# A change to a kernel

A Trainium2 kernel in raw Bass. Each change is traced through the code before it is run; then its result is given, and at the end why.

## The inputs

From the reference program:

~~~python
D_MODEL = 2048
BATCH = 1
SEQ = 256
DEPTH = 2
DEC_BATCH = 8
DEC_SEQ = 8
PAST_LEN = 2048
PAGE_SIZE = 128
N_A_LAYERS = DEPTH // 2
N_B_LAYERS = DEPTH - N_A_LAYERS
HEAD_SIZE_A = 64
N_HEADS_A = D_MODEL // HEAD_SIZE_A
D_DECAY_LORA = max(32, int(round(1.8 * math.sqrt(D_MODEL) / 32)) * 32)
D_AAA_LORA = max(32, int(round(1.8 * math.sqrt(D_MODEL) / 32)) * 32)
HEAD_DIM_B = 128
N_HEADS_B = D_MODEL // HEAD_DIM_B
Q_BLOCK = 128
RMS_EPS = 1e-6
LNX_EPS = 64e-5
kernel_name = "rwkv7_yoco_stickbreaking_step"
_drawn_inputs = setup_inputs
def setup_inputs(seed: int = 0) -> dict:
    key = jax.random.key(seed)
    ks = jax.random.split(key, 32)
    f32 = jnp.float32
    D = D_MODEL
    nrm = lambda i, shape: jax.random.normal(ks[i], shape, f32)
    n_pages = PAST_LEN // PAGE_SIZE
    n_used = DEC_BATCH * n_pages
    n_pool = n_used + max(1, n_used // 4)
    page_table = jax.random.permutation(ks[6], n_pool)[:n_used].reshape(DEC_BATCH, n_pages).astype(jnp.int32)
    return {
        "x_prompt": nrm(0, (BATCH, SEQ, D)),
        "x_sample": nrm(1, (DEC_BATCH, DEC_SEQ, D)),
        "state_shift": nrm(2, (N_A_LAYERS, DEC_BATCH, D)),
        "state_wkv": 0.1 * nrm(3, (N_A_LAYERS, DEC_BATCH, N_HEADS_A, HEAD_SIZE_A, HEAD_SIZE_A)),
        "cache_k": nrm(4, (n_pool, PAGE_SIZE, N_HEADS_B, HEAD_DIM_B)),
        "cache_v": nrm(5, (n_pool, PAGE_SIZE, N_HEADS_B, HEAD_DIM_B)),
        "page_table": page_table,
        "a_norm": 1.0 + 0.02 * nrm(7, (N_A_LAYERS, D)),
        "a_mu": jax.random.uniform(ks[8], (N_A_LAYERS, 6, D), f32),
        "a_w_rkvg": nrm(9, (N_A_LAYERS, 4, D, D)) * D ** -0.5,
        "a_w0": jax.random.uniform(ks[10], (N_A_LAYERS, D), f32, minval=-3.0, maxval=1.0),
        "a_w1": nrm(11, (N_A_LAYERS, D, D_DECAY_LORA)) * D ** -0.5,
        "a_w2": nrm(12, (N_A_LAYERS, D_DECAY_LORA, D)) * 0.1 * D_DECAY_LORA ** -0.5,
        "a_a0": 0.1 * nrm(13, (N_A_LAYERS, D)),
        "a_a1": nrm(14, (N_A_LAYERS, D, D_AAA_LORA)) * D ** -0.5,
        "a_a2": nrm(15, (N_A_LAYERS, D_AAA_LORA, D)) * 0.1 * D_AAA_LORA ** -0.5,
        "a_k_k": 0.85 + 0.05 * nrm(16, (N_A_LAYERS, D)),
        "a_k_a": 1.0 + 0.05 * nrm(17, (N_A_LAYERS, D)),
        "a_r_k": 0.1 * nrm(18, (N_A_LAYERS, N_HEADS_A, HEAD_SIZE_A)),
        "a_lnx_g": 1.0 + 0.02 * nrm(19, (N_A_LAYERS, D)),
        "a_lnx_b": 0.02 * nrm(20, (N_A_LAYERS, D)),
        "a_w_o": nrm(21, (N_A_LAYERS, D, D)) * D ** -0.5,
        "kv_norm": 1.0 + 0.02 * nrm(22, (D,)),
        "w_kv": nrm(23, (D, 2 * D)) * D ** -0.5,
        "b_norm": 1.0 + 0.02 * nrm(24, (N_B_LAYERS, D)),
        "b_w_qg": nrm(25, (N_B_LAYERS, D, 2 * D)) * D ** -0.5,
        "b_logit_bias": jax.random.uniform(ks[28], (N_B_LAYERS, N_HEADS_B), f32, minval=-10.0, maxval=-4.0),
        "b_w_o": nrm(26, (N_B_LAYERS, D, D)) * D ** -0.5,
        "final_norm": 1.0 + 0.02 * nrm(27, (D,)),
    }
def setup_inputs(seed=0):
    import zlib
    import numpy as np
    out = dict(_drawn_inputs(seed))
    spreads = {}
    factors = {'a_w1': 5.793,
     'a_w2': 5.987,
     'a_k_k': 3.556,
     'a_lnx_g': 6.903,
     'a_lnx_b': 6.741,
     'kv_norm': 2.827,
     'b_norm': 8.0,
     'final_norm': 2.828}
    for name, (base, spread) in spreads.items():
        noise = np.random.default_rng([zlib.crc32(name.encode()), seed]).standard_normal(out[name].shape)
        drawn = base * np.exp(spread * noise) if base else spread * noise
        out[name] = __import__('jax').numpy.asarray(drawn.astype(out[name].dtype))
    for name, factor in factors.items():
        out[name] = (out[name] * factor).astype(out[name].dtype)
    return out
~~~

## The kernel

This version passes the check below. Parts that the changes do not touch are left out, as marked.

~~~python
import math
from contextlib import ExitStack
import concourse.bass as bass
from concourse import mybir
F32 = mybir.dt.float32
F32R = mybir.dt.float32r
I32 = mybir.dt.int32
ALU = mybir.AluOpType
ACT = mybir.ActivationFunctionType
P = 128
D = 2048
NM = D // P
SEQ, NB, TS = 256, 8, 8
TOK = SEQ + NB * TS
LORA = 96
NHB, DH = 16, 128
# ... lines 17 to 23 left out
VECS = ["a_norm", "kv_norm", "b_norm", "final_norm", "mu0", "mu1", "mu2", "mu3", "mu4", "mu5",
        "w0", "a0", "k_k", "k_a", "r_k", "lnx_g", "lnx_b"]
VEC = {n: i for i, n in enumerate(VECS)}
PROJ = ["r", "k", "v", "g", "wo", "q", "kk", "kv", "g2", "bo"]
# ... lines 28 to 34 stand in the diff
LEAD = 4
class Core:
    pass
def weight_buffers(nc, ctx, c_):
    def sb(name, shape):
        return ctx.enter_context(nc.sbuf_tensor(c_.name(name), shape, F32))
    c_.sig = sb("sig", [P, 4, TOK])
    c_.xtmp = sb("xtmp", [P, 2, 4, TOK])
    c_.rs = sb("rs", [P, TOK])
def x_buffers(nc, ctx, c_):
    c_.xhi = ctx.enter_context(nc.sbuf_tensor(c_.name("xhi"), [P, NM, TOK], F32R))
    c_.xlo = ctx.enter_context(nc.sbuf_tensor(c_.name("xlo"), [P, NM, TOK], F32R))
def weight_chunk(c_, n, grp, q):
    group = c_.W[n] if isinstance(grp, int) else c_.W[n][bass.ds(grp, 1)].rearrange("o q p k n -> (o q) p k n")
    return (group[grp] if isinstance(grp, int) else group)[q]
def load_group(c_, sp, n, grp, prior):
    for q in range(4):
        if prior is not None:
            sp.wait_ge(c_.wlo_ready, 4 * prior + q + 1)
        sp.dma_start(c_.wraw[:, q], weight_chunk(c_, n, grp, q)).then_inc(c_.w_in[q], 16)
def store_group(c_, sp, n, grp, g_all, spilled):
    sp.wait_ge(c_.evacuated, 4 * g_all + 4 + LEAD)
    dst = c_.spill[SP_I[PROJ[n]]].rearrange("m p t -> p m t")[:, bass.ds(4 * grp, 4), :]
    sp.dma_start(dst, c_.stage[:]).then_inc(c_.stored, 16)
def sp_projection(c_, sp, n, nxt, first_store, groups=4):
# ... lines 60 to 72 left out
def pe_projection(c_, pe, n, x_base, groups=4):
    with pe.Fori(0, groups) as grp:
        g_all = grp + 4 * n
        for q in range(4):
            s = q % 2
            pe.wait_ge(c_.wlo_ready, 4 * g_all + q + 1)
            pe.wait_ge(c_.x_ready, x_base + q + 1)
            for m in range(4):
                if q == 0:
                    pe.wait_ge(c_.evacuated, 4 * g_all + m - 3 + LEAD)
# ... lines 83 to 99 left out
def act_split(c_, act, g_all, q):
    act.wait_ge(c_.w_in[q], 16 * g_all + 16)
# ... lines 102 to 109 left out
    act.activation(c_.whi[:, q % 2], c_.wraw[:, q], ACT.Copy).then_inc(c_.whi_ready, 1)
def dve_split(c_, dve, g_all, q):
    dve.wait_ge(c_.whi_ready, 4 * g_all + q + 1)
    dve.tensor_tensor(c_.wlo[:, q % 2], c_.wraw[:, q], c_.whi[:, q % 2],
                      ALU.subtract).then_inc(c_.wlo_ready, 1)
def act_gate(c_, act, n, g_all, tiles=range(4)):
    if n is None or PROJ[n] not in GATED:
        return
    for m in tiles:
        act.wait_ge(c_.bank_full, 4 * g_all + m + 1)
        act.wait_ge(c_.evacuated, 4 * g_all + m - 3 + LEAD)
        act.activation(c_.sig[:, m], c_.psP[:, m, 0:TOK], ACT.Sigmoid).then_inc(c_.sig_ready, 1)
def dve_evacuate(c_, dve, n, g_all, grp, tiles=range(4), banks=None):
# ... lines 123 to 125 left out
    for m in tiles:
        dve.wait_ge(c_.bank_full, 4 * g_all + m + 1)
        ps = (c_.psP if banks is None else banks)[:, m, 0:TOK]
        if name in RESIDUAL:
            r = c_.resT[:, bass.ds(4 * grp + m, 1), :].rearrange("p a t -> p (a t)")
            dve.tensor_tensor(r, ps, r, ALU.add).then_inc(c_.evacuated, 1)
# ... lines 132 to 156 left out
def act_projection(c_, act, n, prev, roll=None, rolled=None, groups=4, begun=False):
# ... lines 158 to 182 left out
def dve_projection(c_, dve, n, prev, roll=None, rolled=None, source=None, source_now=None, groups=4, begun=False):
# ... lines 184 to 214 left out
        self.sem, self.names, self.n, self.seen = sem, {x: i for i, x in enumerate(names)}, len(names), 0
# ... lines 216 to 225 left out
        self.sem, self.seen = sem, 0
# ... lines 227 to 237 left out
HS = 64
# ... lines 239 to 255 left out
def steps_of(stage, engine, late=None):
# ... lines 257 to 259 left out
    while any(place is not None for place, _ in ahead):
# ... lines 261 to 284 left out
def products_of_chunk(c_, pe, q, m, k, half=None, banks=None):
# ... lines 286 to 295 left out
        self.stage, self.n = stage, n
# ... lines 297 to 316 left out
def mask_buffers(nc, ctx, c_):
    def sb(name, shape):
        return ctx.enter_context(nc.sbuf_tensor("rw_" + name, shape, F32))
    c_.masks = ctx.enter_context(nc.semaphore("rw_masks"))
    c_.blk, c_.blkm, c_.I2 = sb("blk", [P, P]), sb("blkm", [P, P]), sb("I2", [P, HS])
    c_.m8 = sb("m8", [P, L])
    c_.mSI, c_.m3 = sb("mSI", [P, 2, L]), sb("m3", [P, 3, L])
    c_.mFI = sb("mFI", [P, 2, L])
    c_.side = sb("side", [P, 2])
    c_.keep, c_.mJ = sb("keep", [P, TOK]), sb("mJ", [P, NB // 2])
# ... lines 327 to 381 left out
    c_.n_masks = n[0]
# ... lines 383 to 403 left out
def opening_and_mixing(nc, c_, a):
    with ExitStack() as ctx:
        def sb(name, shape, dt=F32):
            return ctx.enter_context(nc.sbuf_tensor(name, shape, dt))
        def sem(name):
            return ctx.enter_context(nc.semaphore(name))
# ... lines 410 to 597 left out
        def _(act):
# ... lines 599 to 643 left out
            def ups():
                for k in range(UPS):
# ... lines 646 to 652 left out
                    act.activation(c_.sig[:, k % 4], psN[:, k % 2, 0:TOK], ACT.Sigmoid,
                                   bias=c_.vec[:, v:v + 1]).then_inc(up_out, 1)
# ... lines 655 to 755 left out
def recurrence(nc, c_, a):
    with ExitStack() as ctx:
        def sem(name):
            return ctx.enter_context(nc.semaphore("rw_" + name))
        def sb(name, shape):
            return ctx.enter_context(nc.sbuf_tensor("rw_" + name, shape, F32))
        F, Q, R = (Stage(nc, ctx, x) for x in "FPR")
        masks, blk, blkm, I2, keep = c_.masks, c_.blk, c_.blkm, c_.I2, c_.keep
        stage = c_.stage
# ... lines 765 to 769 left out
        cs, pm, pi, kk, sq, rn, k2, rk, ka = (sb(x, [P, TOK]) for x in
# ... lines 771 to 788 left out
        psP = c_.psP
# ... lines 790 to 968 left out
        def _(act):
# ... lines 970 to 972 left out
            def front(t, late):
                for name in steps_of("F", "a", late):
# ... lines 975 to 1000 left out
                    elif name == "ka1":
                        loaded(act, "a", t)
                        F.a.done(act.activation(k2[:], ins["a"][:], ACT.Identity, scale=scalar("k_a", t),
                                                bias=less_ka[:, t:t + 1]), name)
# ... lines 1005 to 1025 left out
            def run(t, late):
                if t == 0 and not late:
                    act.wait_ge(c_.stored, g_stored)
                for name in steps_of("R", "a", late):
# ... lines 1030 to 1051 left out
                    elif name == "lnv":
                        R.t.wait(act, "var", t)
                        R.a.done(act.activation(rstd, psR[:, banks_r.of("var"), 0:TOK], ACT.Ln,
                                                bias=c_.consts[:, 1:2]), name)
# ... lines 1056 to 1058 left out
                    elif name == "ong":
                        R.v.wait(act, "on", t)
                        R.a.done(act.activation(OT[t % 2], OT[t % 2], ACT.Identity, scale=scalar("lnx_g", t),
                                                bias=scalar("lnx_b", t)), name)
# ... lines 1063 to 1257 left out
        def _(pe):
# ... lines 1259 to 1428 left out
            def beside(slot):
                if slot == 0:
                    for q in range(4):
                        for m in range(4):
                            yield (4 * q + m) / 16
                            if m == 0:
                                pe.wait_ge(c_.wlo_ready, 4 * LAST_G + q + 1)
                            if q == 0:
                                pe.wait_ge(c_.evacuated, 4 * LAST_G + m - 3 + LEAD)
# ... lines 1438 to 1443 left out
                elif slot in (TILES + 1, TILES + 2):
# ... lines 1445 to 1452 left out
                    for n in which:
                        q, m, k = n // 16, n // 4 % 4, n % 4
                        yield woven[n]
                        if n == 0:
                            Q.v.wait(pe, steps_of("P", "v", 0)[-1], TILES - 1)
                            Q.a.wait(pe, "XB", TILES - 1)
                            R.v.wait(pe, "xl", 3 * QC - 1)
                        if n % 16 == 0:
                            pe.wait_ge(c_.wlo_ready, 4 * FIRST_WO + q + 1)
# ... lines 1462 to 1465 left out
WO, QP, KP, VP, G2, BO = (PB[x] for x in ("wo", "q", "kk", "kv", "g2", "bo"))
GW0 = 4 * WO
NT = 16 * (BO - WO + 1)
MASKED = -1e30
ZW = P + SEQ
KB = 2
NBLK = NPAGE // KB
# ... lines 1473 to 1479 stand in the diff
AT_BIAS = AT_SETS + SHARING
# ... lines 1481 to 1493 stand in the diff
NEWS, NEWLY = HEADS + 26.0, 13.5
BLOCK, BLOCK_WITH_HEADS = 13.4, 10.8
CATCHING_UP = 8.0
BLOCKS = (HEADS - SAMPLE) / BLOCK
ENDING = HEADS + BLOCK_WITH_HEADS * (NK + 1.8 - BLOCKS)
def chunk_time(i):
    if i < FIRST_SHARED:
        return CHUNK * i
    if i < first_chunk(BO):
        return WINDOW + SHARED * (i - FIRST_SHARED)
# ... lines 1504 to 1509 stand in the diff
        return max(block_time(NK - 1, 0.95), head_time(NHB - 1, 2.95))
    if i == first + 1:
        return block_time(NK - 1, 1.45)
    return chunk_time(i - 1) + 0.2
def low_time(i):
    if i == first_chunk(BO) + 1:
        return combine_time(NB - 1) + 2.5
    return split_time(i) + (1.2 if i == first_chunk(BO) else 2.4)
def load_time(i):
    first = first_chunk(BO)
    if i == first:
# ... lines 1521 to 1527 stand in the diff
    return evacuation_time(15, 3) + 3.2 + 0.8 * (m % 4)
def evacuation_time(i, m):
# ... lines 1530 to 1533 left out
def head_time(h, part=0.0):
    return HEADS + HEAD * (h + part)
# ... lines 1536 to 1539 left out
def once_or_twice(u):
    return u + 1 + min(u + 1, SHARING)
def loads_of(k):
    return 32 * (k // 2 + 1 + min(k // 2 + 1, SHARING * NBLK // 2))
def combine_time(b):
    return max(sample_ended(b), new_time(b, 1.0)) + 1.0
def in_weights_place(nc):
    with ExitStack() as place:
# ... lines 1548 to 1566 stand in the diff
            return ctx.enter_context(nc.sbuf_tensor("at_" + name, shape, dt))
        def sem(name):
            return ctx.enter_context(nc.semaphore("at_" + name))
        kraw, vraw = sb("kraw", [P, KRING, KB, NHB, PAGE]), sb("vraw", [P, VRING, D])
        stage, xtmp, rs = sb("stage", [P, 4, TOK]), sb("xtmp", [P, 4, TOK]), sb("rs", [P, TOK])
        qS, gS, oNS = sb("qS", [P, NHB, NEW]), sb("gS", [P, NHB, NEW]), sb("oNS", [P, 2, NHB, NEW])
        oN, oS = oNS[:, 0], oNS[:, 1]
# ... lines 1574 to 1586 stand in the diff
        pn_z, pn_turn, pn_fin, pn_er = psE[:, 0:NEW], psE[0:NEW, 64:192], psE[:, 192:320], psE[:, 320:448]
        k_in, v_in = [sem(f"k_in{j}") for j in range(2)], [sem(f"v_in{j}") for j in range(2)]
        pt_in, fixed_in, late_in, made = sem("pt_in"), sem("fixed_in"), sem("late_in"), sem("made")
# ... lines 1590 to 1595 left out
        rc_ready, arg_ready, att_ready = (sem(x) for x in ("rc", "arg", "att"))
        att_turned, st_ready, laned = sem("att_turned"), sem("st"), sem("laned")
        o_copied, final_summed, final_out = sem("o_copied"), sem("final_summed"), sem("final_out")
        c_scaled, c_added, c_hi, c_low = (sem(x) for x in ("c_scaled", "c_added", "c_hi", "c_low"))
        n_q, n_vturned, n_vnew = sem("n_q"), sem("n_vturned"), sem("n_vnew")
# ... lines 1601 to 1607 stand in the diff
        p_abs, p_exp, p_ln, p_vn, p_att, p_attT = (sem(x) for x in ("p_abs", "p_exp", "p_ln", "p_vn", "p_att", "p_attT"))
        p_hi, p_low = sem("p_hi"), sem("p_low")
        y_scaled, y_normed, y_stored = (sem(x) for x in ("y_scaled", "y_normed", "y_stored"))
        acc, sq = xtmp[:, 0], [xtmp[:, 1 + j] for j in range(3)]
        all_split = 4 * (GW0 + 20)
# ... lines 1613 to 1619 stand in the diff
            return c_.consts[:, 4 + i:5 + i]
        def by_head(x):
            return x.rearrange("p (h q) -> p h q", q=TS)
# ... lines 1623 to 1641 left out
        def gate_home(grp):
            return xtmp if grp == 2 else stage
        def gate_of(h):
            return G[h % GRING][:] if h < 8 else gate_home(h // 4)[:, h % 4, 0:SEQ]
        block = ctx.enter_context(nc.Block())
# ... lines 1647 to 1664 stand in the diff
                u = k // NBLK
                if u >= SHARING:
                    src = a["cache_k"][bass.ds(page(u, k, pg), 1), :, :, :].rearrange("o d h s -> (o d) h s")
                    sp.dma_start(kraw[:, k % KRING, pg], src).then_inc(k_in[k % 2], 16)
                    return
                for b in range(SHARING):
                    src = a["cache_k"][bass.ds(page(b, k, pg), 1), :, 8 * u:8 * u + 8, :].rearrange("o d h s -> (o d) h s")
                    sp.dma_start(kraw[:, k % KRING, b, 8 * pg:8 * pg + 8], src).then_inc(k_in[k % 2], 16)
            def load_value(k, pg):
# ... lines 1674 to 1680 left out
                if i > EXTRA:
                    sp.wait_ge(valued, i - VRING + (i >= EXTRA + 4))
# ... lines 1683 to 1693 left out
            def pages():
# ... lines 1695 to 1700 left out
                keys = [(block_time(k - KRING, 0.4) + 0.1 * pg, load_key, k, pg)
                        for k in range(KRING, NK) for pg in range(KB)]
                values = [(block_time(freed // KB, 1.6 + 0.2 * (freed % KB)), load_value, i // KB, i % KB)
                          for i in range(VRING + 1, KB * (NK - 1)) for freed in (i - VRING - (i < EXTRA + 4),)]
                values += [(block_time(NK - 2, 0.45 + 0.1 * pg), load_value, NK - 1, pg) for pg in range(KB)]
                for t, load, k, pg in sorted(keys + values, key=lambda x: x[0]):
# ... lines 1707 to 1746 stand in the diff
                sp.wait_ge(y_normed, m1 // 4 + 3)
                sp.dma_start(a["o_y"][:, m0:m1], c_.resT[:, m0:m1]).then_inc(y_stored, 16)
# ... lines 1749 to 1751 left out
        def _(pool):
            pool.memset(qp[:], 0.0).then_inc(made, 1)
            def squares(n, j):
                for m in range(12):
                    yield evacuation_time(first_chunk(n) + 4 * (m // 4) + 3, m % 4) + 2.0
                    pool.wait_ge(c_.evacuated, 4 * 4 * n + m + 1 + LEAD)
# ... lines 1758 to 1777 left out
            def news():
                yield HEADS - 1.0
                pool.wait_ge(c_.bank_full, heads_from)
                pool.memset(qn[:], 0.0).then_inc(made, 1)
                pool.wait_ge(made, 2)
                for b in range(NB):
# ... lines 1784 to 1786 left out
                    pool.tensor_copy(padded(qn[:, b % 2]), by_group(b)).then_inc(n_q, 1)
            def heads():
                for h in range(NHB):
# ... lines 1790 to 1795 stand in the diff
                    pool.tensor_tensor(zadd[:], mask, bias[:, h:h + 1].to_broadcast([P, ZW]), ALU.add).then_inc(p_zadd, 1)
            side_by_side(squares(WO, 0), queries(), news(), heads(), squares(BO, 1))
        @block.scalar
        def _(act):
            act.preload_act_table_set("natural_log_exp_and_others")
            def splits():
                for i in range(4, NT):
                    yield split_time(i)
                    n, grp, q, g_all = parts(i)
                    act.wait_ge(c_.w_in[q], 16 * g_all + 16)
# ... lines 1806 to 1812 stand in the diff
                    for m in range(4):
                        yield evacuation_time(i, m)
# ... lines 1815 to 1821 left out
                        act.activation(gate, psP[:, m, 0:TOK], ACT.Exp, scale=-1.0).then_inc(sig_exp, 1)
                        act.wait_ge(sig_exp, k + 1)
                        act.activation(gate, gate, ACT.Ln, bias=c_.ones[:, 0:1]).then_inc(sig_ln, 1)
                        act.wait_ge(sig_ln, k + 1)
                        act.activation(gate, gate, ACT.Exp, scale=-1.0).then_inc(sig_ready, 1)
            def norm(n, j):
                last = first_chunk(n) + 15
                for m in range(12, NM):
                    yield evacuation_time(last, m % 4) + 0.6
                    act.wait_ge(c_.evacuated, 4 * 4 * n + m + 1 + LEAD)
# ... lines 1832 to 1836 left out
                act.activation(rs[:], psM[:, 0:TOK], ACT.Ln, bias=c_.consts[:, 0:1], scale=1.0 / D).then_inc(c_.ln_ready, 1)
                act.wait_ge(c_.ln_ready, j + 2)
                act.activation(rs[:], rs[:], ACT.Exp, scale=-0.5).then_inc(c_.rs_ready, 1)
                if j:
                    act.wait_ge(c_.rs_ready, 3)
                    for i in range(4):
                        act.activation(xtmp[:, i], rs[:], ACT.Copy).then_inc(c_.rs_ready, 1)
            def unscaled():
                v = VEC["b_norm"] * NM
                for m in range(NM):
                    yield unscaled_time(m)
                    act.wait_ge(c_.evacuated, 4 * 4 * WO + m + 1 + LEAD)
                    wait_chunk_used(c_, act, 4 * QP - 1, m // 4)
                    act.activation(c_.xhi[:, m], c_.resT[:, m], ACT.Copy, scale=c_.vec[:, v + m:v + m + 1]).then_inc(un_hi, 1)
            def operands():
                for j in range(20, 28):
# ... lines 1853 to 1856 left out
                    act.activation(quarter(c_.xhi, q), xtmp[:], ACT.Copy).then_inc(c_.xhi_ready, 1)
            def sample():
                for k in range(NK):
# ... lines 1860 to 1869 left out
                    act.activation(w_, w_, ACT.Ln, bias=c_.ones[:, 0:1]).then_inc(ln_ready, 1)
# ... lines 1871 to 1873 left out
            def turned():
                for k in range(NK):
# ... lines 1876 to 1879 left out
                    act.activation(st[:, k % 2].rearrange("p t r -> p (t r)"), psT[:, 0:BK], ACT.Copy).then_inc(st_ready, 1)
            def combined():
                for b in range(NB):
                    yield combine_time(b) + 1.0
                    act.wait_ge(c_added, b + 1)
                    act.activation(of_sequence(c_.xhi, SEQ // TS + b), of_sequence(oS, b), ACT.Copy).then_inc(c_hi, 1)
            def news():
                yield HEADS + 4.0
                act.wait_ge(c_.evacuated, 4 * (4 * KP + 4) + LEAD)
                act.wait_ge(c_.wlo_ready, all_split)
                act.activation(kN[:], oN, ACT.Copy).then_inc(kn_ready, 1)
                yield NEWS - 3.0
                act.wait_ge(n_vturned, 1)
                act.activation(vnew[:, 0:D // 4], psP[0:NEW, 2], ACT.Copy).then_inc(n_vnew, 1)
                act.activation(vnew[:, D // 4:D // 2], psP[0:NEW, 3], ACT.Copy).then_inc(n_vnew, 1)
                act.wait_ge(n_vturned, 2)
                act.activation(vnew[:, D // 2:3 * D // 4], psP[0:NEW, 2], ACT.Copy).then_inc(n_vnew, 1)
                act.activation(vnew[:, 3 * D // 4:D], psP[0:NEW, 3], ACT.Copy).then_inc(n_vnew, 1)
                for b in range(NB):
                    yield new_time(b, 0.15)
                    Nv.wait(act, "z", b)
                    if b:
                        Na.wait(act, "er", b - 1)
# ... lines 1903 to 1918 left out
            def heads():
                for h in range(NHB):
# ... lines 1921 to 1924 left out
                    act.activation(vn[h % 3][:].rearrange("p t d -> p (t d)"), psB[:, 0:SEQ], ACT.Copy).then_inc(p_vn, 1)
# ... lines 1926 to 1929 left out
                    act.activation(wp[:], zp[h % 3][:], ACT.Abs).then_inc(p_abs, 1)
                    act.wait_ge(p_abs, h + 1)
                    act.activation(wp[:], wp[:], ACT.Exp, scale=-1.0).then_inc(p_exp, 1)
                    act.wait_ge(p_exp, h + 1)
                    act.activation(wp[:], wp[:], ACT.Ln, bias=c_.ones[:, 0:1]).then_inc(p_ln, 1)
            def heads_weights():
                for h in range(NHB):
                    yield head_time(h, 1.2)
                    act.wait_ge(p_arg, h + 1)
                    act.activation(zp[h % 3][:], zp[h % 3][:], ACT.Exp).then_inc(p_att, 1)
# ... lines 1940 to 1943 left out
                    act.activation(attT[:], psA[:, 0:ZW], ACT.Copy).then_inc(p_attT, 1)
            def heads_out():
                for h in range(NHB):
                    yield head_time(h, 2.5)
                    act.wait_ge(p_y, h + 1)
                    act.activation(c_.xhi[:, h, 0:SEQ], yp[h % 2][:], ACT.Copy).then_inc(p_hi, 1)
            def ending():
                for m in range(NM):
# ... lines 1952 to 1957 left out
                    v = VEC["final_norm"] * NM + m
                    act.activation(c_.resT[:, m], c_.resT[:, m], ACT.Copy, scale=c_.vec[:, v:v + 1]).then_inc(y_scaled, 1)
            side_by_side(splits(), gates(), norm(WO, 0), unscaled(), operands(), sample(), turned(), combined(), news(), heads(),
                         heads_weights(), heads_out(), norm(BO, 1), ending())
        @block.vector
        def _(dve):
            def splits():
                for i in range(4, NT):
# ... lines 1966 to 1972 stand in the diff
                    name = PROJ[n]
                    for m in range(4):
                        yield evacuation_time(i, m) + (1.6 if name == "g2" else 0.0)
                        dve.wait_ge(c_.bank_full, 4 * g_all + m + 1)
                        ps, k = psP[:, m, 0:TOK], 4 * grp + m
                        if name in RESIDUAL:
                            dve.tensor_tensor(c_.resT[:, k], ps, c_.resT[:, k], ALU.add).then_inc(c_.evacuated, 1)
                            continue
# ... lines 1981 to 1985 left out
                        if name == "g2":
                            dve.wait_ge(sig_ready, k + 1)
                            gate = gate_home(grp)[:, m]
                            dve.tensor_tensor(gate, ps, gate, ALU.mult).then_inc(c_.evacuated, 1)
                            dve.wait_ge(c_.evacuated, 4 * g_all + m + 1 + LEAD)
                            dve.tensor_copy(gS[:, k], gate[:, SEQ:TOK]).then_inc(gs_ready, 1)
                            continue
                        if name == "kk":
# ... lines 1994 to 2004 stand in the diff
                for m in range(12, NM):
                    yield evacuation_time(last, m % 4) + 1.1
# ... lines 2007 to 2025 left out
            def operands():
                for j in range(20, 28):
# ... lines 2028 to 2034 left out
                    dve.tensor_tensor(quarter(c_.xlo, q), xtmp[:], quarter(c_.xhi, q), ALU.subtract).then_inc(c_.x_ready, 1)
            def sample():
                for k in range(NK):
# ... lines 2038 to 2040 left out
                    if k == 0:
                        dve.wait_ge(fixed_in, 16)
# ... lines 2043 to 2054 left out
                    dve.tensor_tensor(z_, z_, w_, ALU.subtract).then_inc(arg_ready, 1)
# ... lines 2056 to 2074 left out
            def combined():
                for b in range(NB):
                    yield combine_time(b)
                    o = of_sequence(oS, b)
                    dve.wait_ge(final_out, once_or_twice(max(b, SHARING - 1)))
# ... lines 2080 to 2085 left out
                    dve.tensor_tensor(of_sequence(c_.xlo, SEQ // TS + b), o, of_sequence(c_.xhi, SEQ // TS + b),
                                      ALU.subtract).then_inc(c_low, 1)
            def news():
                for b in range(NB):
                    yield new_time(b, 0.1)
                    Nt.wait(dve, "scored", b)
                    if b == 0:
                        dve.wait_ge(late_in, 16)
# ... lines 2094 to 2173 left out
        def _(pe):
# ... lines 2175 to 2252 left out
            def news():
                yield NEWS - 5.0
                pe.wait_ge(vs_in, 16)
                pe.wait_ge(c_.evacuated, banks_free)
# ... lines 2257 to 2262 left out
                for b in range(NB):
# ... lines 2264 to 2282 left out
                    for g in range(4):
                        last = pe.matmul(psF[32 * g:32 * g + 32, :], st_n[:, 32 * g:32 * g + 32],
                                         vnew[:, 512 * g:512 * g + 512], start=True, stop=True)
                    Nt.done(last, "valued")
                    Na.wait(pe, "er", b)
                    Nt.done(pe.matmul(pn_er, er[:], c_.ident[:], start=True, stop=True), "spread")
                    yield new_time(b, 0.78)
                    Nv.wait(pe, "l3", b)
                    Nt.done(pe.transpose(pn_fin, osn[:], c_.ident[:]), "picked")
            def heads():
# ... lines 2293 to 2299 stand in the diff
                    if h:
# ... lines 2301 to 2308 stand in the diff
                        pe.wait_ge(p_vn, h)
                    if h >= 2:
                        pe.wait_ge(p_y, h - 1)
                    for t in range(2):
                        last = pe.transpose(psB[:, t * P:(t + 1) * P], V[j][:, t * P:(t + 1) * P], c_.ident[:])
                    last.then_inc(p_vturned, 1)
            def heads_values():
                for h in range(NHB):
                    yield head_time(h, 1.6)
                    pe.wait_ge(p_att, h + 1)
                    pe.wait_ge(p_z, min(h + 2, NHB))
# ... lines 2320 to 2324 left out
                    pe.wait_ge(p_attT, h + 1)
                    pe.wait_ge(p_vn, min(h + 2, NHB))
                    pe.matmul(psB[:, 0:P], v[:, 0], attT[:, 0:P], start=True, stop=True)
                    pe.matmul(psB[:, P:SEQ], v[:, 0], attT[:, P:2 * P], start=True, stop=False)
                    pe.matmul(psB[:, P:SEQ], v[:, 1], attT[:, 2 * P:ZW], start=False, stop=True).then_inc(p_valued, 1)
            side_by_side(projections(), norm(WO, 0), sample(), turns(), news(), heads(), heads_values(), norm(BO, 1))
def program(nc, a):
    c_ = Core()
    with ExitStack() as ctx:
        def sb(name, shape, dt=F32):
            return ctx.enter_context(nc.sbuf_tensor(name, shape, dt))
        def sem(name):
            return ctx.enter_context(nc.semaphore(name))
# ... lines 2338 to 2341 left out
            used.add(x)
            return x
# ... lines 2344 to 2353 stand in the diff
        c_.in_weights_place = in_weights_place(nc)
        c_.wraw = sb("wraw", [P, 4, QC, GW])
        c_.whi = sb("whi", [P, 2, QC, GW], F32R)
        c_.wlo = sb("wlo", [P, 2, QC, GW], F32R)
        c_.psP = ctx.enter_context(nc.psum_tensor("psP", [P, 4, 512], F32))
        c_.wlo_ready = sem("wlo_ready")
        c_.whi_ready = sem("whi_ready")
        c_.evacuated = sem("evacuated")
        c_.stored = sem("stored")
        c_.bank_full = sem("bank_full")
        c_.chunk_used = sem("chunk_used")
        c_.sig_ready = sem("sig_ready")
        c_.xtmp_ready = sem("xtmp_ready")
        c_.xhi_ready = sem("xhi_ready")
        c_.x_ready = sem("x_ready")
        c_.ln_ready = sem("ln_ready")
        c_.rs_ready = sem("rs_ready")
        c_.w_in = [sem(f"w_in{q}") for q in range(4)]
        with ExitStack() as cm:
            mask_buffers(nc, cm, c_)
            c_.stage = cm.enter_context(nc.sbuf_tensor("stage_a", [P, 4, TOK], F32))
# ... lines 2375 to 2377 left out
                c_.delta = ch.enter_context(nc.sbuf_tensor("delta", [P, NM, TOK], F32))
                opening_and_mixing(nc, c_, a)
# ... lines 2380 to 2386 stand in the diff
    for x in ("w0", "a0", "k_k", "k_a", "lnx_g", "lnx_b"):
        rows[x] = inputs["a_" + x][0]
# ... lines 2389 to 2397 left out
def laid_out(inputs):
# ... lines 2399 to 2410 left out
    bias, q, key = inputs["b_logit_bias"][0], np.arange(P), np.arange(SEQ)
# ... lines 2412 to 2425 left out
def kernel(**inputs):
# ... lines 2427 to 2431 left out
    for name, value in laid_out(inputs).items():
        arrays["in_" + name] = np.ascontiguousarray(value)
        a[name] = nc.dram_tensor("in_" + name, arrays["in_" + name].shape,
                                 mybir.dt.from_np(arrays["in_" + name].dtype), kind="ExternalInput").ap()
    for name, shape in OUTS:
        a[name] = nc.dram_tensor(name, shape, F32, kind="ExternalOutput").ap()
    program(nc, a)
# ... lines 2439 to 2445 stand in the diff
    return (np.ascontiguousarray(y[None, :SEQ]), np.ascontiguousarray(y[SEQ:].reshape(NB, TS, D)), np.ascontiguousarray(shift[NB:].reshape(1, 1, D)), np.ascontiguousarray(wkv_p),
            np.ascontiguousarray(k[:SEQ].reshape(1, SEQ, NHB, DH)), np.ascontiguousarray(v[:SEQ].reshape(1, SEQ, NHB, DH)),
            np.ascontiguousarray(shift[:NB].reshape(1, NB, D)), np.ascontiguousarray(wkv_s),
            np.ascontiguousarray(k[SEQ:].reshape(NB, TS, NHB, DH)), np.ascontiguousarray(v[SEQ:].reshape(NB, TS, NHB, DH)))
~~~

## The check

Each version is built for the chip and then run in the instruction-level simulator with its race detector on. The run must end, and the outputs must be finite and agree with the reference within bounds. A version can fail by a data race, a semaphore race, a deadlock, NaN or inf, wrong values, a read of memory that it has not written, or a refusal by the build. The simulator fills memory that was never written with NaN and refuses most reads of bytes that still belong to an earlier tile.

## Change 1, to the kernel above

~~~diff
--- before.py
+++ after.py
@@ -28,7 +28,8 @@
 PB = {n: i for i, n in enumerate(PROJ)}
 GATED = ("g", "g2")
 RESIDUAL = ("wo", "bo")
-SPILL = [n for n in PROJ if n not in RESIDUAL] + ["s", "a"]
+SPILL = [n for n in PROJ if n not in RESIDUAL and n != "q"] + ["s", "a"]
+BY_PARTITION = ("kk", "kv", "g2")
 SP_I = {n: i for i, n in enumerate(SPILL)}
 QC = 4
 GW = 512
@@ -1473,7 +1474,7 @@
 BK = KB * PAGE
 NEW = NB * TS
 NK = NB * NBLK
-KRING, VRING, HRING, GRING = 2, 3, 4, 6
+KRING, VRING, HRING, GRING = 2, 3, 3, 3
 EXTRA = VRING
 SHARING = 2
 AT_BIASQ, AT_LANES, AT_SETS = 0, 1, 5
@@ -1481,13 +1482,14 @@
 AT_MASK = AT_BIAS + NHB
 AT_NEW = AT_MASK + ZW
 AT_COLS = AT_NEW + 2 * NEW - TS
-AT_LATE = AT_COLS - AT_BIAS
+AT_LATE = AT_COLS - AT_MASK
 def first_chunk(n):
     return 16 * (n - WO)
 def parts(i):
     return WO + i // 16, i % 16 // 4, i % 4, GW0 + i // 4
 CHUNK, SHARED = 7.0, 11.8
 FIRST_SHARED = 24
+RAW_PAIR = 20
 WINDOW = FIRST_SHARED * CHUNK
 SAMPLE = WINDOW + 5.0
 HEADS, HEAD = WINDOW + (first_chunk(BO) - FIRST_SHARED) * SHARED + 4.0, 8.7
@@ -1504,6 +1506,10 @@
     return ENDING + CHUNK * (i - first_chunk(BO))
 def chunk_span(i):
     return SHARED if FIRST_SHARED <= i < first_chunk(BO) else CHUNK
+def raw_buffer(i):
+    return i % (4 if i < RAW_PAIR or i >= first_chunk(BO) else 2)
+def raw_before(i):
+    return i - (4 if i < RAW_PAIR + 2 else 2)
 def split_time(i):
     first = first_chunk(BO)
     if i == first:
@@ -1521,7 +1527,7 @@
         return max(block_time(NK - KRING - 1, 0.7), new_time(NB, 0.3), head_time(NHB - 1, 0.6))
     if first < i < first + 4:
         return block_time(NK - 2, 1.7) + 0.1 * (i - first)
-    return low_time(i - 4) + 2.6 + 0.01 * (i % 4)
+    return low_time(raw_before(i)) + 2.6 + 0.01 * (i % 4)
 def unscaled_time(m):
     if m < 12:
         return chunk_time(13 + m // 4) + 0.8 + 1.2 * (m % 4)
@@ -1548,19 +1554,20 @@
         def sb(name, shape):
             return place.enter_context(nc.sbuf_tensor("at_" + name, shape, F32))
         kN, vS = sb("kN", [P, NHB, NEW]), sb("vS", [P, NHB, NEW])
+        K, V = ([sb(f"p_{x}{j}", [P, SEQ]) for j in range(HRING)] for x in "kv")
+        late = sb("late", [P, AT_LATE])
+        sb("pad", [P, QC * GW - 2 * NHB * NEW + QC * GW - 2 * HRING * SEQ - AT_LATE])
+        qP = sb("p_q", [P, NHB, SEQ])
         vnew = sb("vnew", [NEW, D])
-        Q, K, V = ([sb(f"p_{x}{j}", [P, SEQ]) for j in range(HRING)] for x in "qkv")
-        late = sb("late", [P, AT_LATE])
         z_n, w_n = sb("z_new", [P, NEW]), sb("w_new", [P, NEW])
-        sb("pad", [P, 2 * QC * GW - 3 * HRING * SEQ - AT_LATE - 2 * NEW])
         qn, st_n = sb("qn", [P, 2, 4, 160]), sb("st_new", [NEW, P])
         er, osn = sb("er", [P, P]), sb("o_new", [P, DH])
         zp = [sb(f"p_z{j}", [P, ZW]) for j in range(3)]
         G = [sb(f"p_g{j}", [P, SEQ]) for j in range(GRING)]
-        zadd, wp, rp, attT = (sb("p_" + x, [P, ZW]) for x in ("zadd", "w", "rc", "attT"))
+        zadd, wp, rp = (sb("p_" + x, [P, ZW]) for x in ("zadd", "w", "rc"))
         vn = [sb(f"p_vn{j}", [P, 2, P]) for j in range(3)]
         yp = [sb(f"p_y{j}", [P, SEQ]) for j in range(2)]
-    return kN, vS, vnew, Q, K, V, late, z_n, w_n, qn, st_n, er, osn, zp, G, zadd, wp, rp, attT, vn, yp
+    return kN, vS, vnew, qP, K, V, late, z_n, w_n, qn, st_n, er, osn, zp, G, zadd, wp, rp, vn, yp
 def trunk(nc, c_, a):
     with ExitStack() as ctx:
         def sb(name, shape, dt=F32):
@@ -1574,13 +1581,14 @@
         qp = sb("qp", [P, 2, 4, 160])
         z, w = (sb(x, [P, 2, BK]) for x in ("z", "w"))
         st, osb = sb("st", [P, 2, KB, P]), sb("osb", [P, DH])
+        attT = sb("p_attT", [P, ZW])
         pt = sb("pt", [1, NB * NPAGE], I32)
         biasQ = c_.consts[:, 3:4]
         bias_of = [c_.consts[:, 8 + u:9 + u] for u in range(SHARING)] + [biasQ] * (NB - SHARING)
-        kN, vS, vnew, Q, K, V, late, z_n, w_n, qn, st_n, er, osn, zp, G, zadd, wp, rp, attT, vn, yp = c_.in_weights_place
+        kN, vS, vnew, qP, K, V, late, z_n, w_n, qn, st_n, er, osn, zp, G, zadd, wp, rp, vn, yp = c_.in_weights_place
         wraw, whi, wlo, psP = c_.wraw, c_.whi, c_.wlo, c_.psP
-        bias, mask, new_mask = (late[:, x - AT_BIAS:y - AT_BIAS] for x, y in
-                                ((AT_BIAS, AT_MASK), (AT_MASK, AT_NEW), (AT_NEW, AT_COLS)))
+        bias = c_.consts[:, 8 + SHARING:8 + SHARING + NHB]
+        mask, new_mask = (late[:, x - AT_MASK:y - AT_MASK] for x, y in ((AT_MASK, AT_NEW), (AT_NEW, AT_COLS)))
         psO, psS, psT, psM = (ctx.enter_context(nc.psum_tensor("at_ps" + x, [P, 512], F32)) for x in "OSTM")
         ps_fin = psM[:, 0:P]
         psA, psB, psE, psF = (psP[:, j] for j in range(4))
@@ -1601,7 +1609,7 @@
         Nt, Na, Nv = (Marks(sem("new_" + x), names.split()) for x, names in
                        (("t", "scored turned valued spread picked"), ("a", "abs exp ln att er st"),
                         ("v", "z sp rc arg l0 l1 l2 l3 o gate")))
-        p_q_in, p_k_in, p_v_in = ([sem(f"p_{x}_in{j}") for j in range(HRING)] for x in "qkv")
+        p_k_in, p_v_in = ([sem(f"p_{x}_in{j}") for j in range(HRING)] for x in "kv")
         p_g_in = [sem(f"p_g_in{j}") for j in range(GRING)]
         p_scored, p_vturned, p_turned, p_valued = (sem(x) for x in ("p_scored", "p_vturned", "p_turned", "p_valued"))
         p_zadd, p_z, p_sp, p_rc, p_arg, p_y = (sem(x) for x in ("p_zadd", "p_z", "p_sp", "p_rc", "p_arg", "p_y"))
@@ -1613,7 +1621,7 @@
         heads_from = 4 * (GW0 + 20)
         banks_free = 4 * (GW0 + 20) + LEAD
         def spilled_before(n):
-            return 16 * (16 + 4 * (n - QP)) + 1
+            return 16 * (16 + 4 * (n - KP)) + 1
         def times(h):
             return 16 * (h // HRING + 1)
         def lane(i):
@@ -1647,18 +1655,17 @@
         @block.sync
         def _(sp):
             def sample_part(x):
-                return c_.spill[SP_I[x]].rearrange("m p t -> p m t")[:, :, SEQ:TOK]
+                return c_.spill[SP_I[x]][:, :, SEQ:TOK]
             def page(b, k, pg):
                 return sp.value_load(pt[0:1, bass.ds(NPAGE * b + KB * (NBLK - 1 - k % NBLK) + pg, 1)])
             def load_chunk(i):
                 n, grp, q, g_all = parts(i)
-                sp.wait_ge(c_.wlo_ready, 4 * GW0 + i - 3)
+                sp.wait_ge(c_.wlo_ready, 4 * GW0 + (raw_before(i) if i < first_chunk(BO) else i - 4) + 1)
                 if i == first_chunk(BO):
                     Nv.wait(sp, "gate", NB - 1)
-                elif i == first_chunk(BO) + 2:
                     sp.wait_ge(p_z, NHB)
                     sp.wait_ge(p_vturned, NHB)
-                sp.dma_start(wraw[:, q], weight_chunk(c_, n, grp, q)).then_inc(c_.w_in[q], 16)
+                sp.dma_start(wraw[:, raw_buffer(i)], weight_chunk(c_, n, grp, q)).then_inc(c_.w_in[q], 16)
             def load_key(k, pg):
                 if k >= KRING:
                     sp.wait_ge(scored, k - KRING + 1)
@@ -1707,40 +1714,39 @@
                     yield t
                     load(k, pg)
             def stores():
-                for i in range(first_chunk(QP) + 3, first_chunk(BO) - 8, 4):
+                for i in range(first_chunk(KP) + 3, first_chunk(BO) - 8, 4):
                     n, grp, q, g_all = parts(i)
                     yield evacuation_time(i, 3) + 3.0
                     sp.wait_ge(c_.evacuated, 4 * g_all + 4 + LEAD)
-                    dst = c_.spill[SP_I[PROJ[n]]].rearrange("m p t -> p m t")[:, 4 * grp:4 * grp + 4, :]
+                    dst = c_.spill[SP_I[PROJ[n]]][:, 4 * grp:4 * grp + 4, :]
                     sp.dma_start(dst, stage[:]).then_inc(c_.stored, 16)
             def news():
                 yield low_time(first_chunk(BO) - 1) + 2.6
                 sp.wait_ge(c_.wlo_ready, all_split)
                 sp.wait_ge(c_.stored, spilled_before(G2))
-                sp.dma_start(late[:], a["at_fixed"][:, AT_BIAS:AT_COLS]).then_inc(late_in, 16)
+                sp.dma_start(late[:], a["at_fixed"][:, AT_MASK:AT_COLS]).then_inc(late_in, 16)
                 sp.dma_start(vS[:], sample_part("kv")).then_inc(vs_in, 16)
             def heads():
                 for h in range(NHB):
                     j = h % HRING
-                    yield max(head_time(h, -2.6), low_time(first_chunk(BO) - 1) + 2.7)
+                    yield max(head_time(h, -2.3), low_time(first_chunk(BO) - 1) + 2.7)
                     if h >= HRING:
                         sp.wait_ge(p_scored, h - HRING + 1)
                         sp.wait_ge(p_vturned, h - HRING + 1)
-                    sp.dma_start(Q[j][:], c_.spill[SP_I["q"]][h][:, 0:SEQ]).then_inc(p_q_in[j], 16)
-                    sp.dma_start(K[j][:], c_.spill[SP_I["kk"]][h][:, 0:SEQ]).then_inc(p_k_in[j], 16)
-                    sp.dma_start(V[j][:], c_.spill[SP_I["kv"]][h][:, 0:SEQ]).then_inc(p_v_in[j], 16)
+                    sp.dma_start(K[j][:], c_.spill[SP_I["kk"]][:, h, 0:SEQ]).then_inc(p_k_in[j], 16)
+                    sp.dma_start(V[j][:], c_.spill[SP_I["kv"]][:, h, 0:SEQ]).then_inc(p_v_in[j], 16)
             def gates():
                 for h in range(8):
-                    yield max(head_time(h, -1.2), HEADS - 1.0)
+                    yield max(head_time(h, -0.6), HEADS - 1.0)
                     if h == 0:
                         sp.wait_ge(c_.bank_full, heads_from)
                     if h >= GRING:
                         sp.wait_ge(p_y, h - GRING + 1)
-                    elif h % 4 == 0:
+                    if h % 4 == 0:
                         sp.wait_ge(c_.stored, spilled_before(G2) + 16 * (h // 4 + 1))
-                    sp.dma_start(G[h % GRING][:], c_.spill[SP_I["g2"]][h][:, 0:SEQ]).then_inc(p_g_in[h % GRING], 16)
+                    sp.dma_start(G[h % GRING][:], c_.spill[SP_I["g2"]][:, h, 0:SEQ]).then_inc(p_g_in[h % GRING], 16)
             sp.dma_start(pt[:], a["page_table"].rearrange("(o b) n -> o (b n)", o=1)).then_inc(pt_in, 16)
-            sp.dma_start(c_.consts[:, 3:8 + SHARING], a["at_fixed"][:, AT_BIASQ:AT_BIAS]).then_inc(fixed_in, 16)
+            sp.dma_start(c_.consts[:, 3:8 + SHARING + NHB], a["at_fixed"][:, AT_BIASQ:AT_MASK]).then_inc(fixed_in, 16)
             sp.wait_ge(pt_in, 16)
             side_by_side(weights(), pages(), stores(), news(), heads(), gates())
             for m0, m1 in ((0, 4), (4, 8), (8, 12), (12, NM)):
@@ -1790,6 +1796,7 @@
                     yield head_time(h, -0.6)
                     if h == 0:
                         pool.wait_ge(c_.bank_full, heads_from)
+                        pool.wait_ge(fixed_in, 16)
                         pool.wait_ge(late_in, 16)
                     else:
                         pool.wait_ge(p_z, h)
@@ -1806,7 +1813,7 @@
                     wait_chunk_used(c_, act, GW0 + (i - 2) // 4, (i - 2) % 4)
                     if i == first_chunk(BO):
                         act.wait_ge(p_low, NHB)
-                    act.activation(whi[:, i % 2], wraw[:, q], ACT.Copy).then_inc(c_.whi_ready, 1)
+                    act.activation(whi[:, i % 2], wraw[:, raw_buffer(i)], ACT.Copy).then_inc(c_.whi_ready, 1)
             def gates():
                 for i in range(first_chunk(G2) + 3, first_chunk(BO), 4):
                     n, grp, q, g_all = parts(i)
@@ -1966,7 +1973,7 @@
                     yield low_time(i)
                     q = i % 4
                     dve.wait_ge(c_.whi_ready, 4 * GW0 + i + 1)
-                    dve.tensor_tensor(wlo[:, i % 2], wraw[:, q], whi[:, i % 2], ALU.subtract).then_inc(c_.wlo_ready, 1)
+                    dve.tensor_tensor(wlo[:, i % 2], wraw[:, raw_buffer(i)], whi[:, i % 2], ALU.subtract).then_inc(c_.wlo_ready, 1)
             def evacuations():
                 for i in range(3, NT, 4):
                     n, grp, q, g_all = parts(i)
@@ -1994,11 +2001,11 @@
                             if k == 0:
                                 dve.wait_ge(valued, EXTRA + 1)
                             dve.tensor_copy(oN[:, k], psP[:, m, SEQ:TOK])
+                        if name == "q":
+                            dve.tensor_tensor(qP[:, k], psP[:, m, 0:SEQ], rs[:, 0:SEQ], ALU.mult).then_inc(c_.evacuated, 1)
+                            continue
                         if m == 0:
                             dve.wait_ge(c_.stored, spilled_before(n) + 16 * grp)
-                        if name == "q":
-                            dve.tensor_tensor(stage[:, m], ps, rs[:], ALU.mult).then_inc(c_.evacuated, 1)
-                            continue
                         dve.tensor_copy(stage[:, m], ps).then_inc(c_.evacuated, 1)
             def norm(n, j):
                 last = first_chunk(n) + 15
@@ -2293,7 +2300,6 @@
                 for h in range(NHB):
                     j = h % HRING
                     yield head_time(h)
-                    pe.wait_ge(p_q_in[j], times(h))
                     pe.wait_ge(p_k_in[j], times(h))
                     if h == 0:
                         pe.wait_ge(c_.evacuated, banks_free)
@@ -2301,8 +2307,8 @@
                         pe.wait_ge(p_z, h)
                     if h >= 2:
                         pe.wait_ge(p_attT, h - 1)
-                    pe.matmul(psA[:, 0:P], Q[j][:, 0:P], K[j][:, 0:P], start=True, stop=True)
-                    pe.matmul(psA[:, P:ZW], Q[j][:, P:SEQ], K[j][:, 0:SEQ], start=True, stop=True).then_inc(p_scored, 1)
+                    pe.matmul(psA[:, 0:P], qP[:, h, 0:P], K[j][:, 0:P], start=True, stop=True)
+                    pe.matmul(psA[:, P:ZW], qP[:, h, P:SEQ], K[j][:, 0:SEQ], start=True, stop=True).then_inc(p_scored, 1)
                     yield head_time(h, 0.25)
                     pe.wait_ge(p_v_in[j], times(h))
                     if h:
@@ -2344,10 +2350,11 @@
         c_.name = name
         c_.W = a["weights"]
         c_.spill = [a["o_" + x] if x in ("kk", "kv") else
-                    nc.dram_tensor("spill_" + x, [NM, P, TOK], F32, kind="Internal").ap() for x in SPILL]
+                    nc.dram_tensor("spill_" + x, [P, NM, TOK] if x in BY_PARTITION else [NM, P, TOK], F32, kind="Internal").ap()
+                    for x in SPILL]
         c_.ident = sb("ident", [P, P])
         c_.ones = sb("ones", [P, P])
-        c_.consts = sb("consts", [P, 8 + SHARING])
+        c_.consts = sb("consts", [P, 8 + SHARING + NHB])
         c_.vec = sb("vec", [P, NM * len(VECS)])
         c_.resT = sb("resT", [P, NM, TOK])
         x_buffers(nc, ctx, c_)
@@ -2380,7 +2387,7 @@
             recurrence(nc, c_, a)
         trunk(nc, c_, a)
 OUTS = (("o_y", (P, NM, TOK)), ("o_shift", (P, NM, NB + 1)),
-        ("o_wkv_p", (NM, P, HS)), ("o_kk", (NM, P, TOK)), ("o_kv", (NM, P, TOK)),
+        ("o_wkv_p", (NM, P, HS)), ("o_kk", (P, NM, TOK)), ("o_kv", (P, NM, TOK)),
         ("o_wkv_s", (NM, P, NB, HS)))
 def channel_vectors(inputs):
     rows = {f"mu{i}": inputs["a_mu"][0, i] for i in range(6)}
@@ -2439,7 +2446,7 @@
     r = run_bass_kernel_spmd(nc, [arrays], core_ids=[0])
     o = {name: r.results[0][name] for name, _ in OUTS}
     shift = np.transpose(o["o_shift"], (2, 1, 0)).reshape(NB + 1, D)
-    k, v = (o[x].transpose(2, 0, 1) for x in ("o_kk", "o_kv"))
+    k, v = (o[x].transpose(2, 1, 0) for x in ("o_kk", "o_kv"))
     wkv_p = o["o_wkv_p"].reshape(1, 1, 2 * NM, HS, HS).transpose(0, 1, 2, 4, 3)
     wkv_s = o["o_wkv_s"].reshape(NM, 2, HS, NB, HS).transpose(3, 0, 1, 4, 2).reshape(1, NB, 2 * NM, HS, HS)
     y = o["o_y"].transpose(2, 1, 0).reshape(TOK, D)
~~~

### Trace

1. Hunks in order.
   - Spill list loses "q"; BY_PARTITION is new.
   - HRING 4 to 3, GRING 6 to 3.
   - AT_LATE is counted from AT_MASK.
   - RAW_PAIR, raw_buffer, raw_before are new, and load_time uses raw_before.
   - Overlay in the weight buffers: Q goes, qP comes, vnew/z_n/w_n move, attT leaves for its own tensor.
   - bias moves to consts columns 10 to 25.
   - p_q_in goes; spilled_before is rebased on KP.
   - load_chunk waits and slots; stores start at KP; K, V, G and vS read a [P, NM, TOK] layout.
   - Pool waits fixed_in; ACT and DVE splits use raw_buffer.
   - q evacuates into qP; PE reads qP.
   - DRAM shapes and host transposes change.

2. Overlay sizes in fp32 per partition. wraw is 8192 (slots of 2048), whi 4096, wlo 4096. kN+vS = 2048, slot 0. K and V = 2·3·256 = 1536, late = 384+120 = 504, pad = 2048−2048+2048−1536−504 = 8, so slot 1 ends at 4096. qP = 16·256 = 4096, slots 2 and 3. vnew 2048 is whi[0]. Then z_n, w_n 128, qn 1280, st_n, er, osn 384, zp 1152, G 768, zadd/wp/rp 1152, vn 768, yp 512: 6144 in all, ending at 16384. Exactly full, and no piece overruns.

3. SBUF total in trunk, in bytes. Base: ident 512, ones 512, consts 128 (padded), vec 1088, resT/xhi/xlo 61440, weights 65536: 129216. Trunk: kraw 32768, vraw 24576, stage/xtmp/rs 11520, qS/gS/oNS 16384, qp 5120, z/w 4096, st/osb/pt 3072, attT 1536: 99072. Sum 228288 against 224 KiB = 229376, so 1088 are left. The Trainium skill also names 208 KiB after DMA scratch, but the earlier version already takes 226688 and builds, so that carve-out does not bind here. It fits on the printed allocations, with little margin.

4. Does a load overwrite a raw slot too early? first_chunk: QP 16, KP 32, G2 64, BO 80. Chunk 19 uses slot 3. Chunk 20 uses slot 0, raw_before = 16, whose chunk held slot 0. 21 uses slot 1, after 17. 22 uses slot 0, after 20. 50 uses slot 0, after 48. 79 uses slot 1, after 77. Chunk 80 returns to slot 0 and waits only for chunk 76 by wlo_ready, while the last user was 78; but `Nv.wait(sp, "gate", NB - 1)` stands there too, and the news chain starts after all_split = 144 = 64+80. w_in[q] still counts one load per group. Closed.

5. Is qP written while slots 2 and 3 hold weights? The first q evacuation follows chunk 19: `dve.wait_ge(c_.bank_full, 4 * g_all + m + 1)`. bank_full there implies PE consumed wlo of 18 and 19, so both the ACT read and the DVE read of slots 2 and 3 are over. No load touches those slots until 82. Groups 0 to 3 fill heads 0 to 15 with rs applied, as the spill did.

6. qP readers. PE at h = 0 has `pe.wait_ge(c_.evacuated, banks_free)`, 148, which includes every q evacuation. The removed p_q_in wait therefore takes no ordering with it. The end: load 80 now also waits p_z 16 and p_vturned 16, ahead of loads 81 to 83 on the same SP queue. p_z 16 follows the scores of head 15, so qP, K, mask are read out; V is covered by p_vturned.

7. kN, vS, K, V, late are written after all_split. kN carries its own wait on ACT; the DMAs sit behind news() on SP (low_time+2.6 before +2.7). vnew in whi[0]: ACT writes it after n_vturned, which PE issues past banks_free, so PE's matmuls from whi are done. z_n and w_n follow PE's scores of the new tokens. qn and G wait bank_full 144. At the other end, whi[0] is rewritten at split 80, after w_in (hence gate) and `act.wait_ge(p_low, NHB)`. Both halves close.

8. stored counts. kk's first stage write waits 16·16+1 = 257, the value q's first write used to need; G2's is 16·24+1 = 385 after eight kk/kv stores. The stores loop runs i = 35, 39, …, 71: eight kk/kv groups and two g2 groups. Each stage refill waits for the previous store, so a partial later store cannot supply an earlier count. News waits 385 before vS, and K, V come behind it on SP. G waits 401 at h = 0 and 417 at h = 4; with GRING 3 the old `elif` would have skipped h = 4, and the `if` keeps it.

9. Ring counts. K load h waits p_scored and p_vturned ≥ h−2, meaning head h−3, the previous holder. times(15) = 16·(5+1) = 96, and slot 0 gets h = 0, 3, 6, 9, 12, 15: six loads, 96. G load 3 waits p_y ≥ 1, load 7 waits ≥ 5. The DVE wait on p_g_in stands in omitted lines; it cannot be checked.

10. Can SP block on itself? G load 3 stands at head_time(3, −0.6), waiting on head 0, whose chain needs p_z 2 and p_vn 2: K and V of heads 0 and 1, queued at −2.3 and −1.3, earlier. Key pages are queued about 1.5 blocks before use. Load 80 waits p_z 16 at head_time(15, 0.6) or later; K and V 15 were issued at 12.7. No cycle shows in the printed order.

11. bias. The DMA writes consts 3:26 from fixed columns 0:23; AT_BIAS = 7, AT_MASK = 23, so column 10 gets source 7. Pool waits fixed_in 16 before the first zadd. mask = late[0:384], new_mask = late[384:504], from source 23 on. attT keeps its p_attT handshakes in a tensor of its own.

12. Layouts. dst [P, 4, 320] matches stage; K source [P, 256]; vS source [P, 16, 64]. Host (2, 1, 0) turns [d, h, t] into [t, h, d]. store_group still rearranges "m p t", but r, k, v, g keep [NM, P, TOK].

13. Weighing: the riskiest new access is qP in slots 2 and 3, closed by bank_full at the start and by the p_z wait of load 80 at the end. Remaining doubt lies in the 1088 spare bytes and omitted lines. No printed line leads to a failure, so the version is expected to pass.

Verdict before the run: it passes the check (chance of passing: 83 in 100).

### Result

The version was refused by the build.

~~~text
AssertionError: ran out of SBUF while allocating tensor at_pt (dt.int32[1, 128]); need 512B, have 416B (base=228928, top=229344)
  line 2445, in kernel: program(nc, a)
  line 2388, in program: trunk(nc, c_, a)
  line 1585, in trunk: pt = sb("pt", [1, NB * NPAGE], I32)
  line 1574, in sb: return ctx.enter_context(nc.sbuf_tensor("at_" + name, shape, dt))
~~~

## Trying a fix

The message says that `at_pt`, 512 B, finds 416 B between base 228928 and top 229344: 96 B short. Step 3 counted the printed allocations as 228288 B with `pt`, or 227776 B before it. The real base is 1152 B higher and the top is 32 B below 229376. The change added 1536 B by giving `attT` a tensor outside the full weight overlay, and 64 B of padded width to `consts`; the base before `pt` was thus 227328 earlier, and `pt` fitted. A repair has to free at least 96 B in `trunk`. The overlay is exactly full, so `attT` cannot return there unless another piece leaves. `vec` holds mixing, w0 and a0 columns that likely no left-out line of `trunk` reads. All uses of `pt` are printed, so it is the safest tensor to lay over them.

~~~diff
--- before.py
+++ after.py
@@ -1583,5 +1583,5 @@
         st, osb = sb("st", [P, 2, KB, P]), sb("osb", [P, DH])
         attT = sb("p_attT", [P, ZW])
-        pt = sb("pt", [1, NB * NPAGE], I32)
+        pt = c_.pt
         biasQ = c_.consts[:, 3:4]
         bias_of = [c_.consts[:, 8 + u:9 + u] for u in range(SHARING)] + [biasQ] * (NB - SHARING)
@@ -2356,4 +2356,7 @@
         c_.ones = sb("ones", [P, P])
         c_.consts = sb("consts", [P, 8 + SHARING + NHB])
+        with ExitStack() as place:
+            place.enter_context(nc.sbuf_tensor("vec_kept", [P, NM * VEC["mu0"]], F32))
+            c_.pt = place.enter_context(nc.sbuf_tensor("at_pt", [1, NB * NPAGE], I32))
         c_.vec = sb("vec", [P, NM * len(VECS)])
         c_.resT = sb("resT", [P, NM, TOK])
~~~

`pt` now lies on columns 64 to 191 of `vec`, behind the four norms, and takes no space of its own: the printed trunk allocations end at 228928, 416 B under the top. The overlay follows the pattern of `in_weights_place`. It relies on the boundary before `trunk` ordering earlier readers of `vec`, as reused recurrence memory must already be ordered. A left-out late reader of those columns, or a fault that the build refusal hid, remains the risk. Chance of passing: 77 in 100.

The patched version passed the check.

The run confirms that freeing 512 B ends the shortage, and it shows no second fault; the patched version was not run on a chip. The patch cures the fault and keeps the whole change. It gives up columns 64 to 191 of `vec` for any reader in `trunk`; that none is left was a guess at left-out lines. "All uses of `pt` are printed" cannot be known for the same reason.

## Why change 1 failed

The deciding rule is that each SBUF allocation must end at or below the builder's top, and it comes from the message. Before the change `attT` cost no space of its own, because it lay inside the weight buffers, and `consts` was narrower; `pt` then ended with 1504 B to spare. The growth of 1600 B exceeds that spare.

On a chip. The build refuses this version, so no program exists and nothing reaches a chip.

The trace in hindsight. Step 3 went wrong. Its printed shapes add up correctly, but 1152 B were in use that the sum did not hold. The printed lines do not name them; likely they are the builder's own or a small allocation elsewhere. The 226688 B that step 3 gave for the earlier version is low by the same amount: that version ended at 227840 B. Step 3 assumed that the listed tensors were everything and that the limit was the full 224 KiB, and wrote "It fits on the printed allocations" with 1088 B left.

What the code did show was the shape of the risk: a buffer of 1536 B was added to a space with at most 2688 B free by the same sum, and no tensor outside the overlay was removed. Such a margin called for refusal to be weighed seriously, and step 13 mentioned it as part of the remaining doubt.

The Trainium skill's SBUF page counts about 208 KiB usable, but the base before `pt` lies only 1152 B above the counted sum, so step 3 was right not to apply a carve-out of 16 KiB. The patched version passed with everything but the place of `pt` as the change had it.

To carry over. When a change adds to what SBUF must hold, as by moving a buffer out of an overlay into its own tensor, treat a computed margin of about 1 KiB as unproven, since here 1152 B were in use beyond the tensors listed. Compare the bytes added with the spare bytes before the change.
